# Relative-position table built on GpSimd, and mLSTM gate layout changes moved from TensorE to VectorE block transposes

A Trainium2 kernel in Tile, reviewed for correctness before it was run.

## The reference

~~~python
import math
import jax, jax.numpy as jnp
from jax import lax
import numpy as np
D_MODEL = 1024
BATCH = 1
SEQ = 256
DEPTH = 1
MLSTM_HEADS = 4
MLSTM_HEAD_DIM = 256
MLSTM_WIDTH = MLSTM_HEADS * MLSTM_HEAD_DIM
MLSTM_CONV = 4
MLSTM_CHUNK = 64
MOBA_HEADS = 8
MOBA_HEAD_DIM = 128
MOBA_WIDTH = MOBA_HEADS * MOBA_HEAD_DIM
MOBA_BLOCK = 256
MOBA_TOPK = 3
MOBA_Q_CHUNK = 32
NUM_BUCKETS = 32
REL_MAX_DISTANCE = 128
D_FF = 2816
FFN_CONV = 3
ALPHA = (2 * DEPTH) ** 0.25
BETA = (8 * DEPTH) ** -0.25
LN_EPS = 1e-5
SPLIT_SIZES = (MLSTM_WIDTH, MLSTM_WIDTH, MLSTM_WIDTH, MLSTM_WIDTH,
               MLSTM_HEADS, MLSTM_HEADS,
               MOBA_WIDTH, MOBA_WIDTH, MOBA_WIDTH,
               D_MODEL, D_MODEL)
N_IN = 4 * MLSTM_WIDTH + 2 * MLSTM_HEADS + 3 * MOBA_WIDTH + 2 * D_MODEL
MLSTM_V_START = 2 * MLSTM_WIDTH
MLSTM_F_START = 4 * MLSTM_WIDTH + MLSTM_HEADS
MOBA_V_START = 4 * MLSTM_WIDTH + 2 * MLSTM_HEADS + 2 * MOBA_WIDTH
kernel_name = "hybrid_mlstm_moba_convffn_deepnorm"
def _split_cols(t, sizes):
    idx, acc = [], 0
    for s in sizes[:-1]:
        acc += s
        idx.append(acc)
    return jnp.split(t, idx, axis=-1)
def layer_norm(x, g, b):
    xf = x.astype(jnp.float32)
    mu = xf.mean(-1, keepdims=True)
    var = jnp.square(xf - mu).mean(-1, keepdims=True)
    return ((xf - mu) * lax.rsqrt(var + LN_EPS) * g + b).astype(x.dtype)
def causal_dwconv(x, w):
    k, c = w.shape
    return lax.conv_general_dilated(
        x, w[:, None, :], window_strides=(1,), padding=((k - 1, 0),),
        dimension_numbers=("NWC", "WIO", "NWC"), feature_group_count=c)
def to_heads(t, h, d):
    b, s, _ = t.shape
    return t.reshape(b, s, h, d).transpose(0, 2, 1, 3)
def mlstm_chunkwise(q, k, v, i_pre, f_pre):
    B, H, S, Dh = q.shape
    L = MLSTM_CHUNK
    nc = S // L
    def chunks(t):
        return jnp.moveaxis(t.reshape(B, H, nc, L, *t.shape[3:]), 2, 0)
    qf = q.astype(jnp.float32)
    kf = k.astype(jnp.float32) * (Dh ** -0.5)
    vf = v.astype(jnp.float32)
    log_f = jax.nn.log_sigmoid(f_pre.astype(jnp.float32))
    log_i = i_pre.astype(jnp.float32)
    b_cum = jnp.cumsum(chunks(log_f), axis=-1)
    causal = jnp.tril(jnp.ones((L, L), dtype=bool))
    def step(carry, xs):
        C, n, m = carry
        q_c, k_c, v_c, b_c, li_c = xs
        d_intra = jnp.where(causal, b_c[..., :, None] - b_c[..., None, :] + li_c[..., None, :], -jnp.inf)
        inter = b_c + m[..., None]
        m_q = jnp.maximum(inter, d_intra.max(-1))
        w_inter = jnp.exp(inter - m_q)
        s = jnp.einsum("bhld,bhsd->bhls", q_c, k_c) * jnp.exp(d_intra - m_q[..., None])
        num = w_inter[..., None] * jnp.einsum("bhld,bhde->bhle", q_c, C) + jnp.einsum("bhls,bhse->bhle", s, v_c)
        den = w_inter * jnp.einsum("bhld,bhd->bhl", q_c, n) + s.sum(-1)
        h = num / jnp.maximum(jnp.abs(den), jnp.exp(-m_q))[..., None]
        b_last = b_c[..., -1]
        d_state = b_last[..., None] - b_c + li_c
        m_new = jnp.maximum(b_last + m, d_state.max(-1))
        w_prev = jnp.exp(b_last + m - m_new)
        w_k = jnp.exp(d_state - m_new[..., None])
        C = w_prev[..., None, None] * C + jnp.einsum("bhl,bhld,bhle->bhde", w_k, k_c, v_c)
        n = w_prev[..., None] * n + jnp.einsum("bhl,bhld->bhd", w_k, k_c)
        return (C, n, m_new), h
    init = (jnp.zeros((B, H, Dh, Dh), jnp.float32), jnp.zeros((B, H, Dh), jnp.float32),
            jnp.zeros((B, H), jnp.float32))
    _, h = lax.scan(step, init, (chunks(qf), chunks(kf), chunks(vf), b_cum, chunks(log_i)))
    return jnp.moveaxis(h, 0, 2).reshape(B, H, S, Dh)
def head_norm(h, gain):
    mu = h.mean(-1, keepdims=True)
    var = jnp.square(h - mu).mean(-1, keepdims=True)
    hn = (h - mu) * lax.rsqrt(var + LN_EPS)
    B, H, S, Dh = h.shape
    return hn.transpose(0, 2, 1, 3).reshape(B, S, H * Dh) * gain.astype(jnp.float32)
def t5_bucket(rel):
    n = jnp.maximum(rel, 0)
    max_exact = NUM_BUCKETS // 2
    nf = jnp.maximum(n, max_exact).astype(jnp.float32)
    large = max_exact + (jnp.log(nf / max_exact) / math.log(REL_MAX_DISTANCE / max_exact)
                         * (NUM_BUCKETS - max_exact)).astype(jnp.int32)
    large = jnp.minimum(large, NUM_BUCKETS - 1)
    return jnp.where(n < max_exact, n, large)
def moba_attention(q, k, v, rel_bias):
    B, H, S, Dh = q.shape
    nb = -(-S // MOBA_BLOCK)
    s_pad = nb * MOBA_BLOCK
    pad = ((0, 0), (0, 0), (0, s_pad - S), (0, 0))
    k_blocks = jnp.pad(k, pad).reshape(B, H, nb, MOBA_BLOCK, Dh)
    v_blocks = jnp.pad(v, pad).reshape(B, H, nb, MOBA_BLOCK, Dh)
    k_mean = k_blocks.astype(jnp.float32).mean(axis=3)
    topk = min(MOBA_TOPK, nb)
    scale = Dh ** -0.5
    qc = MOBA_Q_CHUNK
    blk_pos = jnp.arange(MOBA_BLOCK, dtype=jnp.int32)
    b_idx = jnp.arange(B)[:, None, None, None]
    h_idx = jnp.arange(H)[None, :, None, None]
    h_idx5 = jnp.arange(H)[None, :, None, None, None]
    def chunk(c):
        start = c * qc
        q_c = lax.dynamic_slice_in_dim(q, start, qc, axis=2)
        q_pos = start + jnp.arange(qc, dtype=jnp.int32)
        own = start // MOBA_BLOCK
        gate = jnp.einsum("bhqd,bhnd->bhqn", q_c.astype(jnp.float32), k_mean)
        gate = jnp.where(jnp.arange(nb) < own, gate, -jnp.inf)
        _, sel = lax.top_k(gate, topk)
        valid = jnp.arange(topk) < own
        k_sel = k_blocks[b_idx, h_idx, sel]
        v_sel = v_blocks[b_idx, h_idx, sel]
        k_pos = sel[..., None] * MOBA_BLOCK + blk_pos
        bias_sel = rel_bias[t5_bucket(q_pos[:, None, None] - k_pos), h_idx5].astype(jnp.float32)
        logit_sel = jnp.einsum("bhqd,bhqtkd->bhqtk", q_c, k_sel).astype(jnp.float32) * scale + bias_sel
        logit_sel = jnp.where(valid[:, None], logit_sel, -jnp.inf)
        k_own = lax.dynamic_index_in_dim(k_blocks, own, axis=2, keepdims=False)
        v_own = lax.dynamic_index_in_dim(v_blocks, own, axis=2, keepdims=False)
        rel_own = q_pos[:, None] - (own * MOBA_BLOCK + blk_pos)[None, :]
        bias_own = jnp.moveaxis(rel_bias[t5_bucket(rel_own)], -1, 0).astype(jnp.float32)
        logit_own = jnp.einsum("bhqd,bhkd->bhqk", q_c, k_own).astype(jnp.float32) * scale + bias_own
        logit_own = jnp.where(rel_own >= 0, logit_own, -jnp.inf)
        logits = jnp.concatenate([logit_sel.reshape(B, H, qc, topk * MOBA_BLOCK), logit_own], axis=-1)
        p = jax.nn.softmax(logits, axis=-1)
        p_sel = p[..., :topk * MOBA_BLOCK].reshape(B, H, qc, topk, MOBA_BLOCK).astype(v.dtype)
        p_own = p[..., topk * MOBA_BLOCK:].astype(v.dtype)
        return (jnp.einsum("bhqtk,bhqtkd->bhqd", p_sel, v_sel)
                + jnp.einsum("bhqk,bhkd->bhqd", p_own, v_own))
    outs = lax.map(chunk, jnp.arange(S // qc))
    return jnp.moveaxis(outs, 0, 2).reshape(B, H, S, Dh)
def hybrid_mixer(x, w_in, b_in, conv_qk, mlstm_norm, rel_bias, w_branch_a, w_branch_b, w_out):
    B, S, _ = x.shape
    proj = jnp.einsum("bsd,dn->bsn", x, w_in) + b_in
    q_m, k_m, v_m, o_m, i_m, f_m, q_b, k_b, v_b, g_a, g_b = _split_cols(proj, SPLIT_SIZES)
    qk = jax.nn.silu(causal_dwconv(jnp.concatenate([q_m, k_m], axis=-1), conv_qk))
    q_m, k_m = jnp.split(qk, 2, axis=-1)
    h_m = mlstm_chunkwise(to_heads(q_m, MLSTM_HEADS, MLSTM_HEAD_DIM),
                         to_heads(k_m, MLSTM_HEADS, MLSTM_HEAD_DIM),
                         to_heads(v_m, MLSTM_HEADS, MLSTM_HEAD_DIM),
                         i_m.transpose(0, 2, 1), f_m.transpose(0, 2, 1))
    y_a = (jax.nn.sigmoid(o_m.astype(jnp.float32)) * head_norm(h_m, mlstm_norm)).astype(x.dtype)
    h_b = moba_attention(to_heads(q_b, MOBA_HEADS, MOBA_HEAD_DIM),
                         to_heads(k_b, MOBA_HEADS, MOBA_HEAD_DIM),
                         to_heads(v_b, MOBA_HEADS, MOBA_HEAD_DIM), rel_bias)
    y_b = h_b.transpose(0, 2, 1, 3).reshape(B, S, MOBA_WIDTH)
    merged = (jax.nn.sigmoid(g_a) * jnp.einsum("bsw,wd->bsd", y_a, w_branch_a)
              + jax.nn.sigmoid(g_b) * jnp.einsum("bsw,wd->bsd", y_b, w_branch_b))
    return jnp.einsum("bsd,de->bse", merged, w_out)
def conv_gated_mlp(x, w_up, conv_ffn, w_down):
    u = causal_dwconv(jnp.einsum("bsd,df->bsf", x, w_up), conv_ffn)
    g, up = jnp.split(u, 2, axis=-1)
    return jnp.einsum("bsf,fd->bsd", jax.nn.silu(g) * up, w_down)
def setup_inputs(seed: int = 0) -> dict:
    key = jax.random.key(seed)
    ks = jax.random.split(key, 16)
    nrm = jax.random.normal
    x = nrm(ks[0], (BATCH, SEQ, D_MODEL), jnp.float32)
    col_scale = jnp.ones((N_IN,), jnp.float32)
    col_scale = col_scale.at[MLSTM_V_START:MLSTM_V_START + MLSTM_WIDTH].set(BETA)
    col_scale = col_scale.at[MOBA_V_START:MOBA_V_START + MOBA_WIDTH].set(BETA)
    w_in = nrm(ks[1], (DEPTH, D_MODEL, N_IN), jnp.float32) * (D_MODEL ** -0.5) * col_scale
    b_in = 0.02 * nrm(ks[2], (DEPTH, N_IN), jnp.float32)
    b_in = b_in.at[:, MLSTM_F_START:MLSTM_F_START + MLSTM_HEADS].add(
        jnp.linspace(3.0, 6.0, MLSTM_HEADS, dtype=jnp.float32))
    conv_qk = nrm(ks[3], (DEPTH, MLSTM_CONV, 2 * MLSTM_WIDTH), jnp.float32) * (MLSTM_CONV ** -0.5)
    mlstm_norm = 1.0 + 0.02 * nrm(ks[4], (DEPTH, MLSTM_WIDTH), jnp.float32)
    rel_bias = 0.1 * nrm(ks[5], (NUM_BUCKETS, MOBA_HEADS), jnp.float32)
    w_branch_a = nrm(ks[6], (DEPTH, MLSTM_WIDTH, D_MODEL), jnp.float32) * (MLSTM_WIDTH ** -0.5)
    w_branch_b = nrm(ks[7], (DEPTH, MOBA_WIDTH, D_MODEL), jnp.float32) * (MOBA_WIDTH ** -0.5)
    w_out = nrm(ks[8], (DEPTH, D_MODEL, D_MODEL), jnp.float32) * (D_MODEL ** -0.5) * BETA
    ln1_g = 1.0 + 0.02 * nrm(ks[9], (DEPTH, D_MODEL), jnp.float32)
    ln1_b = 0.02 * nrm(ks[10], (DEPTH, D_MODEL), jnp.float32)
    w_up = nrm(ks[11], (DEPTH, D_MODEL, 2 * D_FF), jnp.float32) * (D_MODEL ** -0.5)
    conv_ffn = nrm(ks[12], (DEPTH, FFN_CONV, 2 * D_FF), jnp.float32) * (FFN_CONV ** -0.5)
    w_down = nrm(ks[13], (DEPTH, D_FF, D_MODEL), jnp.float32) * (D_FF ** -0.5) * BETA
    ln2_g = 1.0 + 0.02 * nrm(ks[14], (DEPTH, D_MODEL), jnp.float32)
    ln2_b = 0.02 * nrm(ks[15], (DEPTH, D_MODEL), jnp.float32)
    return {"x": x, "w_in": w_in, "b_in": b_in, "conv_qk": conv_qk, "mlstm_norm": mlstm_norm,
            "rel_bias": rel_bias, "w_branch_a": w_branch_a, "w_branch_b": w_branch_b,
            "w_out": w_out, "ln1_g": ln1_g, "ln1_b": ln1_b, "w_up": w_up, "conv_ffn": conv_ffn,
            "w_down": w_down, "ln2_g": ln2_g, "ln2_b": ln2_b}
def reference(x, w_in, b_in, conv_qk, mlstm_norm, rel_bias, w_branch_a, w_branch_b, w_out,
              ln1_g, ln1_b, w_up, conv_ffn, w_down, ln2_g, ln2_b):
    for l in range(DEPTH):
        mix = hybrid_mixer(x, w_in[l], b_in[l], conv_qk[l], mlstm_norm[l], rel_bias,
                           w_branch_a[l], w_branch_b[l], w_out[l])
        x = layer_norm(ALPHA * x + mix, ln1_g[l], ln1_b[l])
        ffn = conv_gated_mlp(x, w_up[l], conv_ffn[l], w_down[l])
        x = layer_norm(ALPHA * x + ffn, ln2_g[l], ln2_b[l])
    return x
_drawn_inputs = setup_inputs
def setup_inputs(seed=0):
    import zlib
    import numpy as np
    out = dict(_drawn_inputs(seed))
    spreads = {}
    factors = {'mlstm_norm': 24.868,
     'rel_bias': 24.701,
     'ln1_g': 2.737,
     'ln1_b': 2.814,
     'ln2_g': 8.261,
     'ln2_b': 8.244}
    for name, (base, spread) in spreads.items():
        noise = np.random.default_rng([zlib.crc32(name.encode()), seed]).standard_normal(out[name].shape)
        drawn = base * np.exp(spread * noise) if base else spread * noise
        out[name] = __import__('jax').numpy.asarray(drawn.astype(out[name].dtype))
    for name, factor in factors.items():
        out[name] = (out[name] * factor).astype(out[name].dtype)
    return out
~~~

## The kernel before

This version passed the check below.

Parts that the change does not touch are left out, as marked.

~~~python
import math
from contextlib import ExitStack
import numpy as np
import concourse.bass as bass
import concourse.tile as tile
from concourse import mybir
from concourse._compat import with_exitstack
F32 = mybir.dt.float32
F32R = mybir.dt.float32r
BF16 = mybir.dt.bfloat16
AF = mybir.ActivationFunctionType
ALU = mybir.AluOpType
PSUM = bass.MemoryType.PSUM
DRAM = bass.MemoryType.DRAM
P = 128
S = 256
D = 1024
KT = D // P
NG = 4
D_FF = 2816
NF = D_FF // P
NB = 32
REL_MAX = 128
ALPHA = 2.0 ** 0.25
EPS = 1e-5
ATT_SCALE = 128.0 ** -0.5
NEG = -1.0e30
LTOE = 384
WCOLS = KT * 264 + 64
V_BQM, V_BKM, V_BQB, V_BKB, V_BVB, V_BGA, V_BGB = 0, 8, 16, 24, 32, 40, 48
V_CQK, V_NORM, V_LN1G, V_LN1B, V_CFF = 56, 120, 128, 136, 144
NV = V_CFF + 3 * 2 * NF
O_QM, O_KM, O_VM, O_O, O_I, O_F = 0, 1024, 2048, 3072, 4096, 4100
O_QB, O_KB, O_VB, O_GA, O_GB = 4104, 5128, 6152, 7176, 8200
# ... lines 35 to 55 left out
class Kernel:
    def __init__(self, ctx, tc, wst, wif, xt, x, vec, rows, bif, rel, ident, onehot, out):
        self.ctx, self.tc, self.nc = ctx, tc, tc.nc
        self.wst, self.wif_d, self.xt_d, self.x_d, self.vec_d = wst, wif, xt, x, vec
# ... lines 60 to 64 left out
    def load(self, s):
        if s >= len(self.order):
            return
        t = self.stream.tile([P, 2048], F32, tag="raw", name=f"raw{s}", bufs=3)
# ... lines 69 to 71 left out
    def split_into(self, wh, wl, raw):
        self.nc.scalar.copy(wh, raw)
        self.nc.vector.tensor_sub(wl, raw, wh.bitcast(F32))
    def split(self, s):
        for f in self.split_parts(s):
            f()
    def split_parts(self, s):
# ... lines 79 to 84 left out
        else:
            wh = self.stream.tile([P, WCOLS], F32R, tag="wh", name=f"wh{s}", bufs=3)
            wl = self.stream.tile([P, WCOLS], F32R, tag="wl", name=f"wl{s}", bufs=3)
# ... lines 88 to 90 left out
        wh, wl = (t[:, a - e:a + 2048 + z + 2 * last] for t in (wh, wl))
        edges = sorted({0, 256 if e else 0, 512 if s == 4 else 0, 2048 if self.order[s][0] == "up" and self.order[s][1] >= 6 else 1024, 2048 - n, 2048})
        cuts = [(*(t[:, self.col(s, b):self.col(s, b) + d - b] for t in (wh, wl)), raw[:, b:d])
                for b, d in zip(edges, edges[1:])]
        self.w[s] = (wh, wl)
        if last:
            self.summed[self.order[s][1] - (NF // 2 - 3)] = s, raw
        return [lambda c=c: self.split_into(*c) for c in cuts]
    def row_sums(self, n):
        s, raw = self.summed[n]
# ... lines 101 to 103 left out
    def split_sums(self, n):
        s, _ = self.summed.pop(n)
        a = self.col(s, D)
        wh, wl = (bass.AP(t.tensor, t.offset + D, [list(t.ap[0]), [a, 2], [1, 2]]) for t in self.w[s])
        self.split_into(wh, wl, self.sums[:, n])
    def col(self, s, c):
        e, z, n, _ = odd(*self.order[s])
        return c + (e if c >= 256 else 0) + (z if c >= 2048 - n else 0)
    def mm3(self, ps, ah, al, bh, bl, start, stop, first=None, only=(0, 1, 2)):
        a = (ah if first is None else first, ah, al)
        b = (bh, bl, bh)
        for i in only:
            self.nc.tensor.matmul(ps, a[i], b[i], start=start and i == 0, stop=stop and i == 2)
    def mm_feat(self, s, ps, xh, xl, mid=None):
        wh, wl = self.w.pop(s)
        _, _, n, first = odd(*self.order[s])
        ks = list(range(KT))
        for i, j in enumerate((1, 0) if first and n == P else (0, 1)):
            if i and mid:
                mid()
            js = ks[-1:] + ks[:-1] if first and 256 - n <= j * P else ks
            for k in js:
                a = self.col(s, k * 256 + j * P)
                self.mm3(ps[:, j, :], wh[:, a:a + P], wl[:, a:a + P], xh[:, k, :], xl[:, k, :], k == js[0],
                         k == js[-1])
    def mm_tok(self, s, ps, xh, xl, toks=(0, 1), kouter=False, ks=range(KT), first=None, only=(0, 1, 2),
               ends=(0, KT - 1)):
        todo = [(k, t) for k in ks for t in toks] if kouter else [(k, t) for t in toks for k in ks]
        for k, t in todo:
            c = slice(t * P, (t + 1) * P)
            a = self.col(s, k * 256)
            wh, wl = (w[:, a:a + 256] for w in self.w[s])
            self.mm3(ps[t], xh[:, k, c], xl[:, k, c], wh, wl, k == ends[0], k == ends[1],
                     first if (k, t) == todo[0] else None, only)
    def ps_main(self, name):
        return self.psum.tile([P, 2, 256], F32, tag="mm", name=name, bufs=3)
    def ps_side(self, shape, name):
        return self.psum.tile(shape, F32, tag="sd", name=name, bufs=5)
    def run(self):
        tc, nc, ctx = self.tc, self.nc, self.ctx
        const = ctx.enter_context(tc.tile_pool(name="const", bufs=1))
        self.stream = ctx.enter_context(tc.tile_pool(name="stream", bufs=3))
        self.psum = ctx.enter_context(tc.tile_pool(name="psum", bufs=1, space=PSUM))
        dram = ctx.enter_context(tc.tile_pool(name="dram", bufs=1, space=DRAM))
        self.const = const
        ctx.enter_context(tc.manual_schedule())
        y_cm = tc.tile_pool(name="y", bufs=1, side="right")
        yp = y_cm.__enter__()
        mix_cm = tc.tile_pool(name="mix", bufs=1)
        mp = mix_cm.__enter__()
        self.yp, self.mp = yp, mp
        pre_cm = tc.tile_pool(name="pre", bufs=1)
        self.xp = xp = pre_cm.__enter__()
        warm = xp.tile([P, 512], BF16, name="warm")
        nc.vector.memset(warm, 0.0)
        wps = self.ps_side([P, 512], "warm_ps")
        for i in range(8):
            nc.tensor.matmul(wps, warm[:, :P], warm, start=True, stop=True)
        xraw = xp.tile([P, KT, S], F32, tag="xraw", name="xraw")
        xth = mp.tile([P, KT, S], F32R, name="xth")
        xtl = mp.tile([P, KT, S], F32R, name="xtl")
        self.xth, self.xtl = xth, xtl
        bo = xp.tile([P, D], F32, name="bo")
        self.bvm = mp.tile([P, D], F32, name="bvm")
        bif = xp.tile([P, 8], F32, name="bif")
        ident = const.tile([P, P], F32, name="ident")
        vec = const.tile([P, NV], F32, name="vec")
        rel = xp.tile([2 * NB, 8], F32, name="rel")
        onehot = xp.tile([2 * NB, S], F32, name="onehot")
        self.wif = xp.tile([P, KT, 8], F32, name="wif")
        self.xfirst = mp.tile([P, P + 16], F32R, name="xfirst")[:, 16:]
        sga = yp.tile([P, KT, S], F32, name="sga")
        self.sg = {"ga": sga, "gb": yp.tile([P, KT, S], F32, name="sgb")}
        yah, yal = (yp.tile([P, KT * S + 64], F32R, name=n) for n in ("yah", "yal"))
        self.yah, self.yal = (t[:, 0:KT * S].rearrange("p (k s) -> p k s", k=KT) for t in (yah, yal))
        self.ybh = yp.tile([P, KT, S], F32R, name="ybh")
        self.ybl = yp.tile([P, KT, S], F32R, name="ybl")
        self.sigo = sigo = mp.tile([P, 2, D], F32, name="sigo")
        self.ident, self.vec = ident, vec
        raw = [self.stream.tile([P, 2048], F32, tag="raw", name=f"raw{s}", bufs=3) for s in range(2)]
        raw += [self.sg["gb"].rearrange("p k s -> p (k s)"), sigo.rearrange("p k s -> p (k s)")]
        whl = [tuple(self.stream.tile([P, WCOLS], F32R, tag=n, name=f"{n}{s}", bufs=3) for n in ("wh", "wl"))
# ... lines 186 to 191 left out
        pieces = {0: 1, 1: 1, 2: 1, 3: 1, 4: 2, 6: 2}
        for k, (s, c) in enumerate(cut):
            dma(xraw[:, k], self.xt_d[:, k])
            for t in (2, 3, s) if k < 2 else (2, s, 3):
                if t == s:
                    dma(raw[s][:, c], self.wst[s, :, c])
                elif k in pieces:
                    d = slice(k * 256, (k + pieces[k]) * 256)
                    dma(raw[t][:, d], self.wst[t, :, d])
                if t == 3 and k == 0:
                    nc.gpsimd.dma_start(self.wif, self.wif_d)
            if k == 3:
                dma(brow.rearrange("p (a d) -> p a d", a=2), self.rows_d[0:2, :].unsqueeze(0))
                dma(bif, self.bif_d.to_broadcast([P, 8]))
        nc.gpsimd.partition_broadcast(bo, brow[:, 0:D])
        nc.gpsimd.partition_broadcast(self.bvm, brow[:, D:2 * D])
        twice = (2, NB)
        small = [(vec, self.vec_d), (ident, self.ident_d)]
        for t, d in ((rel, self.rel_d.unsqueeze(0).to_broadcast([*twice, 8])),
                     (onehot, self.onehot_d[:, 0:S].unsqueeze(0).to_broadcast([*twice, S]))):
            small.append((t, d))
        v3 = [t.rearrange("p (k f) -> p k f", k=KT) for t in whl[3]]
        for k, (s, c) in enumerate(cut):
            self.split_into(xth[:, k], xtl[:, k], xraw[:, k])
            if k == 0:
                nc.gpsimd.tensor_copy(self.xfirst, xth[:, 0, 0:P])
            n = pieces.get(k, 0)
            d = slice(k * 256, (k + n) * 256)
            if n:
                self.split_into(whl[2][0][:, d], whl[2][1][:, d], raw[2][:, d])
            if k >= 2:
                self.split_into(whl[s][0][:, c], whl[s][1][:, c], raw[s][:, c])
            if k == 0:
                self.split_into(v3[0][:, :, 256:264], v3[1][:, :, 256:264], self.wif)
            if n:
                self.split_into(*(t[:, k:k + n, 0:256] for t in v3),
                                raw[3][:, d].rearrange("p (k f) -> p k f", k=n))
            if k < 2:
                self.split_into(whl[s][0][:, c], whl[s][1][:, c], raw[s][:, c])
        both = xp.tile([2 * NB, 8], F32R, name="relhl")
        oneh = self.ybl.rearrange("p k s -> p (k s)")[0:2 * NB, 0:S]
        def rel_split():
            nc.scalar.copy(both, rel)
            nc.scalar.copy(oneh, onehot)
            nc.vector.tensor_sub(both[NB:], rel[NB:], both[NB:].bitcast(F32))
        self.step_o(whl, bo)
        for s in range(4, 9):
            if s == 7:
                self.split(4)
            self.load(s)
            if s < 6:
                for _ in range(2):
                    dma(*small.pop(0))
        g = nc.gpsimd
        self.hl = {n: (mp.tile([P, 2, S], F32R, name=n + "h"), mp.tile([P, 2, S], F32R, name=n + "l"))
                   for n in ("qm", "km", "kb")}
        self.qb = [mp.tile([P, 2, P], d, name=f"qb{n}") for n, d in (("h", F32R), ("l", F32R), ("f", F32))]
        self.kbf = mp.tile([P, 2, P], F32, name="kbf")
        self.vb = [mp.tile([P, S], d, name=f"vb{n}") for n, d in (("h", F32R), ("l", F32R), ("f", F32))]
        self.vmh = mp.tile([P, 2, 258], F32R, name="vmh")
        self.vml = mp.tile([P, 2, 258], F32R, name="vml")
# ... lines 253 to 255 left out
        self.cbuf = mp.tile([P, 2, S + 3], F32, name="cbuf")
        for j in range(2):
            g.memset(self.cbuf[:, j, 0:3], 0.0)
        self.nM = mp.tile([P, S], F32, name="nM")
        self.nMb = mp.tile([P, S], F32, name="nMb")
        self.toe = mp.tile([P, 2, S], F32, name="toe")
        self.cv = {n: mp.tile([P, 2, S], F32, name="cv" + n) for n in ("qm", "km")}
        self.ones4 = xp.tile([4, 2 * S], F32, name="ones4")
        g.memset(self.ones4[:, 0:S], 1.0)
        g.memset(self.ones4[:, S:2 * S], 0.0)
        self.mhalf = const.tile([P, 2], F32, name="mhalf")
        for j in range(2):
            g.memset(self.mhalf[:, j:j + 1], -0.5)
        N = len(self.order)
        self.start_g = {}
        for s, (kind, i) in enumerate(self.order):
            if kind == "qm":
                self.start_g[i] = s
        self.pst = {}
        self.rel_bias_expand(both, oneh, rel_split)
        self.gates_schedule(bif)
        for gi in range(NG):
            self.group_schedule(gi)
        self.table = dram.tile([8, LTOE], F32, name="table")
        self.mrows = dram.tile([4, S], F32, name="mrows")
        att_cm = tc.tile_pool(name="att", bufs=1)
        post_cm = tc.tile_pool(name="post", bufs=1)
        mg_cm = tc.tile_pool(name="merged", bufs=1)
        ffn_cm = tc.tile_pool(name="ffn", bufs=1)
        ahead_cm = tc.tile_pool(name="ahead", bufs=1, side="right")
        first = {k: self.order.index((k, 0)) for k in ("wa", "wo", "up")}
        for f in [self.gate_sums] + self.o_sums:
            f()
        self.split(5)
        for s, (kind, i) in list(enumerate(self.order))[4:]:
            if s == 10:
                pre_cm.__exit__(None, None, None)
                self.open_att(att_cm.__enter__())
            if s == first["wa"]:
                self.elem_work(s)
                att_cm.__exit__(None, None, None)
# ... lines 297 to 299 left out
                self.mgh = mg.tile([P, KT, S], F32R, name="mgh")
                self.mgl = mg.tile([P, KT, S], F32R, name="mgl")
            if s == first["wo"]:
# ... lines 303 to 305 left out
                for j in range(2):
                    self.extra[first["up"] + j] = tuple(
                        zp.tile([P, 2112], F32R, name=f"ahead{n}{j}") for n in "hl")
            if s == first["up"]:
# ... lines 310 to 312 left out
                self.fp.tile([P, 24], F32, name="gap")
            late = s == first["up"]
            self.elem_work(s, [] if late else self.split_parts(s + 2))
            self.load(s + 5)
            if s in (first["wo"], first["wo"] + 1):
                self.split(s + 4)
            getattr(self, "step_" + kind)(s, i)
            for f in self.side_pe.pop(s, []):
                f()
            if late:
                self.split(s + 2)
        self.finish()
        ahead_cm.__exit__(None, None, None)
        ffn_cm.__exit__(None, None, None)
        post_cm.__exit__(None, None, None)
    def elem_work(self, s, split=()):
        work = self.evac.pop(s - 1, [])
        work = (list(work) if isinstance(work, (list, tuple)) else [work]) + self.side_elem.pop(s, [])
        work = self.mixed.pop(s, lambda w: w)(work)
        split = list(split)
        for f in work:
            if f is not None:
                f()
            elif split:
                split.pop(0)()
        for f in split:
            f()
    def open_att(self, ap):
        self.ap = ap
        self.pt = [(ap.tile([P, 2, P], F32R, name=f"pth{i}"), ap.tile([P, 2, P], F32R, name=f"ptl{i}"),
                    ap.tile([P, P], F32, name=f"ptf{i}")) for i in range(2)]
    def backward(self, t):
        return bass.AP(t.tensor, t.offset + S - 1, [list(t.ap[0]), [-1, S]])
    def load_band(self, g):
        t = self.table[2 * g:2 * g + 2, 1:S + 1].unsqueeze(0)
        rows = bass.AP(t.tensor, t.offset, [[1, P], *t.ap[1:]])
        self.nc.gpsimd.dma_start(self.toe, rows)
    def step_o(self, whl, bo):
        nc = self.nc
        mm = nc.tensor.matmul
        banks = [[self.ps_side([P, 512], f"ps_o0{t}") for t in "ab"]]
        banks += [[t.rearrange("p a b -> p (a b)")[:, 0:n] for t in (self.ps_main(f"ps_o{c}a"),
                                                                   self.ps_side([P, 2, 256], f"ps_o{c}b"))]
                  for c, n in ((2, 256), (3, 264))]
        self.psg = banks[2]
        def rows(k):
            a, b = (t[:, k % 4 * 512:k % 4 * 512 + 512] for t in whl[k // 4])
            for i, n in ((1, 256), (2, 264), (0, 0)) if k < 2 else ((1, 256), (0, 0), (2, 264)):
                yield (banks[i], *((t[:, k * n:k * n + n] for t in whl[i + 1]) if i else (a, b)))
        for k in range(KT):
            def go(ps, x, w, start, stop):
                for t in range(2):
                    mm(ps[t], x[:, k, t * P:(t + 1) * P], w, start=start and k == 0, stop=stop and k == KT - 1)
            for ps, wh, wl in rows(k):
                go(ps, self.xth, wh, True, False)
                go(ps, self.xtl, wh, False, False)
                go(ps, self.xth, wl, False, True)
        cols = [slice(0, 512), slice(512, 768), slice(768, D)]
        def add(i, t):
# ... lines 372 to 379 left out
    def step_conv(self, s, n, g):
        nc = self.nc
        ps = self.ps_main(f"ps_{n}{g}")
        self.mm_feat(s, ps, self.xth, self.xtl)
        vb = (V_BQM if n == "qm" else V_BKM) + 2 * g
        ct = (0 if n == "qm" else 8) + 2 * g
        buf, cv = self.cbuf, self.cv[n]
        vec = self.vec
        def tap(t, j):
            c = V_CQK + t * 16 + ct + j
            return vec[:, c:c + 1]
        def taps():
            for j in range(2):
                nc.scalar.activation(buf[:, j, 3:], ps[:, j, :], AF.Identity, bias=vec[:, vb + j:vb + j + 1])
            for j in range(2):
                nc.scalar.activation(cv[:, j, :], buf[:, j, 3:], AF.Copy, scale=tap(3, j))
            for t in (2, 1, 0):
                for j in range(2):
                    nc.vector.scalar_tensor_tensor(cv[:, j, :], buf[:, j, t:t + S], tap(t, j), cv[:, j, :],
                                                   op0=ALU.mult, op1=ALU.add)
        def act():
            for m in ("qm", "km"):
                nc.scalar.activation(self.cv[m], self.cv[m], AF.Silu)
            for m in ("qm", "km"):
                self.split_into(*self.hl[m], self.cv[m])
        self.evac[s] = [taps, None, None, act] if n == "km" else [taps]
    def step_qm(self, s, g, *a):
        self.step_conv(s, "qm", g)
    def step_km(self, s, g, *a):
        self.step_conv(s, "km", g)
    def step_qb(self, s, g, *a):
        ps = self.ps_main(f"ps_qb{g}")
        self.mm_feat(s, ps, self.xth, self.xtl)
        h, l, f = self.qb
        self.evac[s] = lambda: self.split_heads(ps, V_BQB + 2 * g, slice(P, S), h, l, f)
    def step_kb(self, s, g, *a):
        ps = self.ps_main(f"ps_kb{g}")
        self.mm_feat(s, ps, self.xth, self.xtl)
        h, l = self.hl["kb"]
        self.evac[s] = lambda: self.split_heads(ps, V_BKB + 2 * g, slice(0, S), h, l, self.kbf)
    def split_heads(self, ps, voff, part, h, l, f):
        nc = self.nc
        bias = [self.vec[:, voff + j:voff + j + 1] for j in range(2)]
        for j in range(2):
            nc.scalar.activation(h[:, j, :], ps[:, j, part], AF.Identity, bias=bias[j])
        for j in range(2):
            nc.scalar.activation(f[:, j, :], ps[:, j, 0:P], AF.Identity, bias=bias[j])
        for j in range(2):
            nc.vector.scalar_tensor_tensor(l[:, j, :], ps[:, j, part], bias[j], h[:, j, :].bitcast(F32),
                                           op0=ALU.add, op1=ALU.subtract)
    def step_vm(self, s, g, *a):
# ... lines 431 to 433 left out
        tmp = self.mp.tile([P, 2, 256], F32, tag="vtmp", name=f"vtmp{g}")
        def add():
            row = self.bvm[:, g * 256:(g + 1) * 256].unsqueeze(1).to_broadcast([P, 2, 256])
            nc.vector.tensor_add(tmp, ps, row)
        def cut():
            self.split_into(self.vmh[:, :, 0:256], self.vml[:, :, 0:256], tmp)
        self.evac[s] = [add, cut]
    def step_vb(self, s, g, *a):
        nc = self.nc
        ps = self.ps_main(f"ps_vb{g}")
        self.mm_tok(s, [ps[:, 0, :], ps[:, 1, :]], self.xth, self.xtl, first=self.xfirst if g == NG - 1 else None)
        h, l, f = self.vb
        def evac():
            self.split_into(h, l, ps[:, 0, :])
            nc.scalar.copy(f, ps[:, 1, :])
        self.evac[s] = evac
    def step_gate(self, s, n, g, voff):
# ... lines 451 to 453 left out
        def evac():
            for j in range(2):
                b = self.vec[:, voff + 2 * g + j:voff + 2 * g + j + 1]
                nc.scalar.activation(self.sg[n][:, 2 * g + j, :], ps[:, j, :], AF.Identity, bias=b)
        self.evac[s] = evac
    def step_ga(self, s, g, *a):
        self.step_gate(s, "ga", g, V_BGA)
    def step_gb(self, s, g, *a):
        self.step_gate(s, "gb", g, V_BGB)
    def rel_bias_expand(self, rel, onehot, split):
        nc = self.nc
        st = {}
        def pe():
            st["ps"] = ps = self.ps_side([8, S], "ps_rel")
            nc.tensor.matmul(ps, rel, onehot, start=True, stop=True)
        def elem():
            ev = self.xp.tile([8, LTOE], F32, name="ev")
            nc.vector.tensor_scalar(ev[:, P:LTOE], self.backward(st["ps"]), 1.0 / ATT_SCALE, None, op0=ALU.mult)
            nc.vector.memset(ev[:, 0:P], NEG)
            nc.gpsimd.dma_start(self.table, ev)
            self.load_band(0)
        self.side_elem.setdefault(4, []).append(split)
        self.mixed[4] = lambda w: w[-1:] + w[:-1]
        self.side_pe.setdefault(4, []).append(pe)
        self.side_elem.setdefault(5, []).append(elem)
    def gates_schedule(self, bif):
        nc, mp = self.nc, self.xp
        st = {}
        v = nc.vector
        def e0():
            gt = mp.tile([P, 2, 8], F32, name="gt")
            for t in range(2):
                v.tensor_add(gt[:, t, :], self.psg[t][:, 256:264], bif)
            st["gt"] = gt
        def p0():
            ps = self.ps_side([4, 2, S], "ps_gt")
            for w in range(2):
                for t in range(2):
                    nc.tensor.transpose(ps[:, w, t * P:(t + 1) * P], st["gt"][:, t, 4 * w:4 * w + 4], self.ident)
            st["ps"] = ps
        def e1():
            ps = st["ps"]
            big = mp.tile([P, KT, S], F32, tag="xraw", name="gates")
            fs, t1, F, G, M, nFM, nM = (big[0:4, k, :] for k in range(7))
            v.tensor_copy(fs, ps[:, 1, :])
            v.scalar_tensor_tensor(t1, fs, -1.0, fs, op0=ALU.mult, op1=ALU.min)
            st["g"] = fs, t1, F, G, M, nFM, nM
        def e1a():
            t1 = st["g"][1]
            nc.scalar.activation(t1, t1, AF.Exp)
            nc.scalar.activation(t1, t1, AF.Ln, bias=1.0)
        def e1b():
            fs, t1, F, G, M, nFM, nM = st["g"]
            one = self.ones4[:, 0:S]
            v.scalar_tensor_tensor(fs, fs, 0.0, t1, op0=ALU.min, op1=ALU.subtract)
            v.tensor_tensor_scan(F, one, fs, 0.0, op0=ALU.mult, op1=ALU.add)
        def e1c():
            fs, t1, F, G, M, nFM, nM = st["g"]
            v.tensor_sub(G, st["ps"][:, 0, :], F)
            v.tensor_tensor_scan(M, self.ones4[:, S:2 * S], G, 0.0, op0=ALU.max, op1=ALU.max)
        def e1d():
            fs, t1, F, G, M, nFM, nM = st["g"]
            v.tensor_scalar(self.nM[0:4, :], M, -1.0, None, op0=ALU.mult)
            v.scalar_tensor_tensor(nFM, F, -1.0, M, op0=ALU.mult, op1=ALU.subtract)
            st.update(G=G, nFM=nFM)
            nc.sync.dma_start(self.mrows, self.nM[0:4, :])
        def p1():
            ps = self.ps_side([P, 2, 2, 4], "ps_gc")
            for w, n in enumerate(("G", "nFM")):
                for t in range(2):
                    nc.tensor.transpose(ps[:, w, t, :], st[n][:, t * P:(t + 1) * P], self.ident[0:4, 0:4])
            st["gc"] = ps
        def e2():
            self.gcol = self.const.tile([P, 2, 4], F32, name="gcol")
            self.floor = self.const.tile([P, 2, 4], F32, name="floor")
            nc.scalar.copy(self.gcol, st["gc"][:, 0])
            self.floor_exp = lambda: nc.scalar.activation(self.floor, st["gc"][:, 1], AF.Exp)
        b = self.start_g[0]
        self.gate_sums = e0
        self.side_pe.setdefault(b, []).append(p0)
        self.mixed[b + 1] = lambda w: w[0:1] + [e1, None, None] + w[1:] + [e1a]
        self.mixed[b + 2] = lambda w: w + [e1b, None, e1c, None, e1d]
        self.side_pe.setdefault(b + 5, []).append(p1)
        self.gate_cols = e2
    def group_schedule(self, g):
        nc = self.nc
        v, a = nc.vector, nc.scalar
        st = {}
        b = self.start_g[g]
        def row_m():
            nc.sync.dma_start(self.nMb, self.mrows[g:g + 1, :].to_broadcast([P, S]))
        def pe_s():
            qh, ql = self.hl["qm"]
            kh, kl = self.hl["km"]
            pss = self.ps_side([P, 2, S], f"pss{g}")
            for k in range(2):
                self.mm3(pss[:, 1, :], kh[:, k, 0:P], kl[:, k, 0:P], qh[:, k, :], ql[:, k, :], k == 0, k == 1)
            for k in range(2):
                nc.tensor.matmul(pss[:, 0, P:], self.cv["km"][:, k, P:], self.cv["qm"][:, k, P:],
                                 start=k == 0, stop=k == 1)
            st["pss"] = pss
        def el_w():
            if g == 0:
                self.gate_cols()
            wt = self.ap.tile([P, 3, P], F32, tag="wt", name=f"wt{g}")
            psw = self.nMb
            a.activation(wt[:, 0, :], psw[:, P:], AF.Exp, bias=self.gcol[:, 1, g:g + 1])
            a.activation(wt[:, 1:3, :], psw, AF.Exp, bias=self.gcol[:, 0, g:g + 1])
            nc.gpsimd.affine_select(wt[:, 0:2, :], wt[:, 0:2, :], pattern=[[0, 2], [1, P]], base=0,
                                    channel_multiplier=-1, compare_op=ALU.is_ge, fill=0.0)
            st["wt"] = wt
        def el_s():
            sp = st["wt"]
            src = st["pss"].rearrange("p t c -> p (t c)")[:, P:]
            v.scalar_tensor_tensor(sp.rearrange("p t c -> p (t c)"), src, 1.0 / 16.0,
                                   sp.rearrange("p t c -> p (t c)"), op0=ALU.mult, op1=ALU.mult)
            sph = self.ap.tile([P, 3, P], F32R, tag="sph", name=f"sph{g}")
            spl = self.ap.tile([P, 3, P], F32R, tag="spl", name=f"spl{g}")
            a.copy(sph, sp)
            st["sp"] = (sph, spl)
            st["spf"] = sp
# ... lines 575 to 577 left out
        def pe_n():
            sph, spl = st["sp"]
            n0 = self.ps_side([P, 258], f"psn0_{g}")
            n1 = self.ps_side([P, 258], f"psn1_{g}")
            vh, vl = self.vmh, self.vml
            self.mm3(n0, sph[:, 1, :], spl[:, 1, :], vh[:, 0, :], vl[:, 0, :], True, True)
            self.mm3(n1, sph[:, 2, :], spl[:, 2, :], vh[:, 0, :], vl[:, 0, :], True, False)
            self.mm3(n1, sph[:, 0, :], spl[:, 0, :], vh[:, 1, :], vl[:, 1, :], False, True)
            st["n"] = (n0, n1)
        def el_n1():
            mv = self.ap.tile([P, 2, 2], F32, tag="mv", name=f"mv{g}")
            den = self.ap.tile([P, 2], F32, tag="den", name=f"den{g}")
            scl = self.ap.tile([P, 2], F32, tag="scl", name=f"scl{g}")
            yt = self.ap.tile([P, 2, S], F32, tag="yt", name=f"yt{g}")
            bs = self.ap.tile([P, 2, 6], F32, tag="bs", name=f"bs{g}")
            n = st["n"]
            T = range(2)
            for t in T:
                v.bn_stats(bs[:, t, :], n[t][:, 0:S])
            for t in T:
                v.tensor_scalar(den[:, t:t + 1], n[t][:, S:S + 1], -1.0, None, op0=ALU.mult)
            for t in T:
                v.scalar_tensor_tensor(den[:, t:t + 1], n[t][:, S:S + 1], self.floor[:, t, g:g + 1], den[:, t:t + 1],
                                       op0=ALU.max, op1=ALU.max)
            for t in T:
# ... lines 603 to 605 left out
        def el_n1b():
            mv, den, scl, yt = st["nn"]
            n = st["n"]
            for t in range(2):
                v.scalar_tensor_tensor(yt[:, t, :], n[t][:, 0:S], mv[:, t, 0:1],
                                       self.sigo[:, t, g * S:(g + 1) * S], op0=ALU.subtract, op1=ALU.mult)
                if t == 0:
                    v.tensor_mul(scl, mv[:, :, 1], den)
            v.tensor_mul(scl, scl, den)
            v.tensor_scalar(scl, scl, EPS, None, op0=ALU.add)
            nc.gpsimd.tensor_tensor(scl, scl, self.mhalf, op=ALU.pow)
            st["yt"], st["scl"], st["den"] = yt, scl, den
        def el_n2():
# ... lines 619 to 622 left out
        def pe_y():
            psy = self.ps_side([P, 2, S], f"psy{g}")
            for j in range(2):
                for t in range(2):
                    nc.tensor.transpose(psy[:, j, t * P:(t + 1) * P], st["yt"][:, t, j * P:(j + 1) * P], self.ident)
            st["psy"] = psy
        def el_y():
            for j in range(2):
                c = 2 * g + j
                gain = self.vec[:, V_NORM + c:V_NORM + c + 1]
                a.activation(self.yah[:, c, :], st["psy"][:, j, :], AF.Copy, scale=gain)
                v.scalar_tensor_tensor(self.yal[:, c, :], st["psy"][:, j, :], gain, self.yah[:, c, :].bitcast(F32),
                                       op0=ALU.mult, op1=ALU.subtract)
        def pe_l(i):
            qh, ql, qf = self.qb
# ... lines 638 to 648 left out
        def el_l(i):
            h = 2 * g + i
            ps = st["l", i]
            lg = self.ap.tile([P, 3, P], F32, tag="lg", name=f"lg{h}", bufs=2)
            mx = self.ap.tile([P, 2], F32, tag="mx", name=f"mx{h}", bufs=2)
            sm = self.ap.tile([P, 2], F32, tag="sm", name=f"sm{h}", bufs=2)
# ... lines 655 to 728 left out
    def open_post(self, pp):
        nc = self.nc
        self.pp = pp
        self.xtok = pp.tile([P, 2, D], F32, name="xtok")
        nc.gpsimd.dma_start(self.xtok, self.x_d.rearrange("(t p) d -> p t d", p=P))
        self.load_ln_rows(0)
        self.x1 = pp.tile([P, 2, D], F32, name="x1")
        self.x1h = pp.tile([P, KT, S], F32R, name="x1h")
        self.x1l = pp.tile([P, KT, S], F32R, name="x1l")
    def load_ln_rows(self, i):
        self.lnrow = []
        for j in range(2):
            t = self.pp.tile([P, D], F32, tag=f"lnrow{j}", name=f"lnrow{i}{j}")
# ... lines 742 to 766 left out
    def step_wo(self, s, c, *a):
# ... lines 768 to 776 left out
        def mm(t, cc, ks=range(KT)):
            self.mm_tok(w0 + cc, [self.dst[0][cc], self.dst[1][cc]], self.mgh, self.mgl, toks=(t,), ks=ks)
        def pre(t, cols, bank):
            self.ln_part(self.st[t], self.xtok[:, t, :], self.acc[t][bank], cols)
        if c == 0:
# ... lines 782 to 812 left out
    def ln_tiles(self, name):
        pp = self.pp
        return {"r": pp.tile([P, D], F32, tag="lnr", name="r" + name, bufs=2),
                "bs": pp.tile([P, 3, 6], F32, tag="lnbs", name="bs" + name, bufs=2),
                "mv": pp.tile([P, 2], F32, tag="lnmv", name="mv" + name, bufs=2),
                "rs": pp.tile([P, 1], F32, tag="lnrs", name="rs" + name, bufs=2), "n": 0}
    def ln_part(self, st, res, acc, cols):
        v = self.nc.vector
        c = slice(*cols)
# ... lines 822 to 824 left out
    def ln_scale(self, st):
# ... lines 826 to 828 left out
        nc.gpsimd.tensor_tensor(st["rs"], st["rs"], self.mhalf[:, 0:1], op=ALU.pow)
    def ln_apply(self, out, st, cols):
        self.ln_center(st, cols)
        self.ln_gain(out, st, cols)
    def ln_center(self, st, cols):
        v = self.nc.vector
        for c in cols:
            v.scalar_tensor_tensor(st["r"][:, c], st["r"][:, c], st["mv"][:, 0:1], self.lnrow[0][:, c],
                                   op0=ALU.subtract, op1=ALU.mult)
    def ln_gain(self, out, st, cols):
        v = self.nc.vector
        for c in cols:
# ... lines 841 to 857 left out
    def step_up(self, s, i, *a):
# ... lines 859 to 861 left out
        if i < 2:
# ... lines 863 to 878 left out
            tu = self.fp.tile([P, 2, 2, S], F32, name="tu")
            def copy():
                for j in range(2):
                    self.nc.scalar.copy(tu[:, j], self.pt_up[j])
# ... lines 883 to 902 left out
    def up_evac(self, i, get_ps):
# ... lines 904 to 908 left out
        def conv():
            ps = get_ps()
            cu = st["cu"] = pp.tile([P, 2, S], F32, tag="cu", name=f"cu{i}", bufs=3)
# ... lines 912 to 918 left out
        def gate():
            cu = st["cu"]
            hh = pp.tile([P, S], F32R, tag="hh", name=f"hh{i}", bufs=6)
            hl = pp.tile([P, S], F32R, tag="hlo", name=f"hl{i}", bufs=6)
# ... lines 923 to 934 left out
    def step_dn(self, s, d, *a):
        nc = self.nc
        if d == 0:
# ... lines 938 to 941 left out
            self.sums = self.fp.tile([P, 3, 2, 2], F32, name="sums")
            nc.gpsimd.memset(self.sums, 0.0)
            self.few = self.fp.tile([P, 8], F32, name="few")
            self.unit = self.fp.tile([P, P], F32R, name="unit")
            self.res = [self.fp.tile([P, 256], F32R, name=f"res{n}") for n in "hl"]
            self.quarter = self.ps_side([P, 256], "ffn12")
        d0 = NF // 2 - 3
        def mm(dd, kk, t, ps, cols, fresh=0, more=False):
            b = self.col(self.order.index(("dn", dd)), kk * D)
            w = [x[:, b + cols[0]:b + cols[1]] for x in self.w[self.order.index(("dn", dd))]]
# ... lines 952 to 1007 left out
    def finish(self):
        nc, v, g, act = self.nc, self.nc.vector, self.nc.gpsimd, self.nc.scalar
        r, c = self.st[1]["r"], self.x1[:, 0, :]
        junk = self.fp.tile([P, 512], F32, name="junk")
# ... lines 1012 to 1046 left out
_INS = ["wst", "wif", "xt", "x", "vec", "rows", "bif", "rel", "ident", "onehot"]
def _buckets(n):
    half = NB // 2
    nf = np.maximum(n, half).astype(np.float32)
    large = half + (np.log(nf / np.float32(half)) / math.log(REL_MAX / half) * (NB - half)).astype(np.int32)
    return np.where(n < half, n, np.minimum(large, NB - 1))
def _layout(w_in, b_in, conv_qk, mlstm_norm, rel_bias, w_branch_a, w_branch_b, w_out, ln1_g, ln1_b, w_up, conv_ffn,
            w_down, ln2_g, ln2_b, x):
    def cols(w, off, n=256):
        return w[:, off:off + n].reshape(KT, P, n).transpose(1, 0, 2).reshape(P, KT * n)
    start = {"o": O_O, "qm": O_QM, "km": O_KM, "vm": O_VM, "qb": O_QB, "kb": O_KB, "vb": O_VB, "ga": O_GA, "gb": O_GB}
# ... lines 1058 to 1092 left out
def kernel(**inputs):
# ... lines 1094 to 1100 left out
    for name in _INS:
        a = np.ascontiguousarray(lay[name])
        arrays[f"in_{name}_dram"] = a
        args.append(nc.dram_tensor(f"in_{name}_dram", a.shape, mybir.dt.from_np(a.dtype), kind="ExternalInput").ap())
    args.append(nc.dram_tensor("out_0_dram", (1, S, D), F32, kind="ExternalOutput").ap())
# ... lines 1106 to 1110 left out
~~~

## The change

The change takes two small preparatory jobs off TensorE and out of PSUM. The relative-bias table is no longer a one-hot matmul: the [8, 32] bias is loaded head-major, and GpSimd fills each run of equal buckets with one broadcast multiply before storing the table. The gate pre-activations are turned into rows, and the finished gate values back into columns, by VectorE 32×32 block transposes with GpSimd copies that gather or scatter the four partition quadrants. Both jobs start earlier and free several side PSUM banks.

~~~diff
--- before.py
+++ after.py
@@ -167,10 +167,9 @@
         self.bvm = mp.tile([P, D], F32, name="bvm")
         bif = xp.tile([P, 8], F32, name="bif")
         ident = const.tile([P, P], F32, name="ident")
         vec = const.tile([P, NV], F32, name="vec")
-        rel = xp.tile([2 * NB, 8], F32, name="rel")
-        onehot = xp.tile([2 * NB, S], F32, name="onehot")
+        rel = xp.tile([8, NB], F32, name="rel")
         self.wif = xp.tile([P, KT, 8], F32, name="wif")
         self.xfirst = mp.tile([P, P + 16], F32R, name="xfirst")[:, 16:]
         sga = yp.tile([P, KT, S], F32, name="sga")
         self.sg = {"ga": sga, "gb": yp.tile([P, KT, S], F32, name="sgb")}
@@ -204,13 +203,9 @@
                 dma(brow.rearrange("p (a d) -> p a d", a=2), self.rows_d[0:2, :].unsqueeze(0))
                 dma(bif, self.bif_d.to_broadcast([P, 8]))
         nc.gpsimd.partition_broadcast(bo, brow[:, 0:D])
         nc.gpsimd.partition_broadcast(self.bvm, brow[:, D:2 * D])
-        twice = (2, NB)
-        small = [(vec, self.vec_d), (ident, self.ident_d)]
-        for t, d in ((rel, self.rel_d.unsqueeze(0).to_broadcast([*twice, 8])),
-                     (onehot, self.onehot_d[:, 0:S].unsqueeze(0).to_broadcast([*twice, S]))):
-            small.append((t, d))
+        small = [(vec, self.vec_d), (ident, self.ident_d), (rel, self.rel_d.rearrange("b h -> h b"))]
         v3 = [t.rearrange("p (k f) -> p k f", k=KT) for t in whl[3]]
         for k, (s, c) in enumerate(cut):
             self.split_into(xth[:, k], xtl[:, k], xraw[:, k])
             if k == 0:
@@ -227,21 +222,15 @@
                 self.split_into(*(t[:, k:k + n, 0:256] for t in v3),
                                 raw[3][:, d].rearrange("p (k f) -> p k f", k=n))
             if k < 2:
                 self.split_into(whl[s][0][:, c], whl[s][1][:, c], raw[s][:, c])
-        both = xp.tile([2 * NB, 8], F32R, name="relhl")
-        oneh = self.ybl.rearrange("p k s -> p (k s)")[0:2 * NB, 0:S]
-        def rel_split():
-            nc.scalar.copy(both, rel)
-            nc.scalar.copy(oneh, onehot)
-            nc.vector.tensor_sub(both[NB:], rel[NB:], both[NB:].bitcast(F32))
         self.step_o(whl, bo)
         for s in range(4, 9):
             if s == 7:
                 self.split(4)
             self.load(s)
             if s < 6:
-                for _ in range(2):
+                for _ in range(2 if s == 4 else 1):
                     dma(*small.pop(0))
         g = nc.gpsimd
         self.hl = {n: (mp.tile([P, 2, S], F32R, name=n + "h"), mp.tile([P, 2, S], F32R, name=n + "l"))
                    for n in ("qm", "km", "kb")}
@@ -271,21 +260,22 @@
         for s, (kind, i) in enumerate(self.order):
             if kind == "qm":
                 self.start_g[i] = s
         self.pst = {}
-        self.rel_bias_expand(both, oneh, rel_split)
+        self.table = dram.tile([8, LTOE], F32, name="table")
+        self.mrows = dram.tile([4, S], F32, name="mrows")
         self.gates_schedule(bif)
+        self.gate_sums()
+        self.rel_bias_expand(rel)
         for gi in range(NG):
             self.group_schedule(gi)
-        self.table = dram.tile([8, LTOE], F32, name="table")
-        self.mrows = dram.tile([4, S], F32, name="mrows")
         att_cm = tc.tile_pool(name="att", bufs=1)
         post_cm = tc.tile_pool(name="post", bufs=1)
         mg_cm = tc.tile_pool(name="merged", bufs=1)
         ffn_cm = tc.tile_pool(name="ffn", bufs=1)
         ahead_cm = tc.tile_pool(name="ahead", bufs=1, side="right")
         first = {k: self.order.index((k, 0)) for k in ("wa", "wo", "up")}
-        for f in [self.gate_sums] + self.o_sums:
+        for f in self.o_sums:
             f()
         self.split(5)
         for s, (kind, i) in list(enumerate(self.order))[4:]:
             if s == 10:
@@ -459,83 +449,79 @@
     def step_ga(self, s, g, *a):
         self.step_gate(s, "ga", g, V_BGA)
     def step_gb(self, s, g, *a):
         self.step_gate(s, "gb", g, V_BGB)
-    def rel_bias_expand(self, rel, onehot, split):
-        nc = self.nc
-        st = {}
-        def pe():
-            st["ps"] = ps = self.ps_side([8, S], "ps_rel")
-            nc.tensor.matmul(ps, rel, onehot, start=True, stop=True)
-        def elem():
-            ev = self.xp.tile([8, LTOE], F32, name="ev")
-            nc.vector.tensor_scalar(ev[:, P:LTOE], self.backward(st["ps"]), 1.0 / ATT_SCALE, None, op0=ALU.mult)
-            nc.vector.memset(ev[:, 0:P], NEG)
-            nc.gpsimd.dma_start(self.table, ev)
-            self.load_band(0)
-        self.side_elem.setdefault(4, []).append(split)
-        self.mixed[4] = lambda w: w[-1:] + w[:-1]
-        self.side_pe.setdefault(4, []).append(pe)
-        self.side_elem.setdefault(5, []).append(elem)
+    def rel_bias_expand(self, rel):
+        g = self.nc.gpsimd
+        ev = self.xp.tile([8, LTOE], F32, name="ev")
+        g.memset(ev[:, 0:P], NEG)
+        bucket = _buckets(np.arange(S))
+        one = int(np.argmax(bucket[1:] == bucket[:-1]))
+        runs = [(0, one, 0)]
+        for b in range(one, NB):
+            d = np.flatnonzero(bucket == b)
+            runs.append((int(d[0]), int(d[-1]) + 1, b))
+        for lo, hi, b in runs:
+            src = rel[:, b:b + 1].to_broadcast([8, hi - lo]) if lo else rel[:, 0:hi]
+            g.tensor_scalar(ev[:, P + lo:P + hi], src, 1.0 / ATT_SCALE, None, op0=ALU.mult)
+        g.dma_start(self.table, ev)
+        self.load_band(0)
     def gates_schedule(self, bif):
         nc, mp = self.nc, self.xp
         st = {}
-        v = nc.vector
+        v, g = nc.vector, nc.gpsimd
         def e0():
-            gt = mp.tile([P, 2, 8], F32, name="gt")
+            big = mp.tile([P, KT, S], F32, tag="xraw", name="gates")
+            g.memset(big[:, 7, :], 0.0)
+            g.memset(big[0:32, 0:6:5, :], 0.0)
+            gt, gx = big[:, 7, 0:P], big[:, 7, P:2 * P]
+            g4 = gt.rearrange("p (t w c) -> p t w c", t=2, w=2)
             for t in range(2):
-                v.tensor_add(gt[:, t, :], self.psg[t][:, 256:264], bif)
-            st["gt"] = gt
-        def p0():
-            ps = self.ps_side([4, 2, S], "ps_gt")
-            for w in range(2):
-                for t in range(2):
-                    nc.tensor.transpose(ps[:, w, t * P:(t + 1) * P], st["gt"][:, t, 4 * w:4 * w + 4], self.ident)
-            st["ps"] = ps
+                v.tensor_add(g4[:, t, :, 0:4], self.psg[t][:, 256:264].rearrange("p (w c) -> p w c", w=2),
+                             bif.rearrange("p (w c) -> p w c", w=2))
+            v.transpose(gx, gt)
+            for j in range(4):
+                src = gx[32 * j:32 * j + 4, :].rearrange("p (t w c) -> p w t c", t=2, w=2)
+                dst = big[0:4, 0:4:3, :].rearrange("p w (t j c) -> p w t j c", t=2, j=4)[:, :, :, j, :]
+                g.tensor_copy(dst, src)
+            st["g"] = G, t1, F, fs, M, nFM = [big[0:4, k, :] for k in range(6)]
+            st["big"] = big
         def e1():
-            ps = st["ps"]
-            big = mp.tile([P, KT, S], F32, tag="xraw", name="gates")
-            fs, t1, F, G, M, nFM, nM = (big[0:4, k, :] for k in range(7))
-            v.tensor_copy(fs, ps[:, 1, :])
+            G, t1, F, fs, M, nFM = st["g"]
             v.scalar_tensor_tensor(t1, fs, -1.0, fs, op0=ALU.mult, op1=ALU.min)
-            st["g"] = fs, t1, F, G, M, nFM, nM
         def e1a():
             t1 = st["g"][1]
             nc.scalar.activation(t1, t1, AF.Exp)
             nc.scalar.activation(t1, t1, AF.Ln, bias=1.0)
         def e1b():
-            fs, t1, F, G, M, nFM, nM = st["g"]
+            G, t1, F, fs, M, nFM = st["g"]
             one = self.ones4[:, 0:S]
             v.scalar_tensor_tensor(fs, fs, 0.0, t1, op0=ALU.min, op1=ALU.subtract)
             v.tensor_tensor_scan(F, one, fs, 0.0, op0=ALU.mult, op1=ALU.add)
         def e1c():
-            fs, t1, F, G, M, nFM, nM = st["g"]
-            v.tensor_sub(G, st["ps"][:, 0, :], F)
+            G, t1, F, fs, M, nFM = st["g"]
+            v.tensor_sub(G, G, F)
             v.tensor_tensor_scan(M, self.ones4[:, S:2 * S], G, 0.0, op0=ALU.max, op1=ALU.max)
         def e1d():
-            fs, t1, F, G, M, nFM, nM = st["g"]
+            G, t1, F, fs, M, nFM = st["g"]
             v.tensor_scalar(self.nM[0:4, :], M, -1.0, None, op0=ALU.mult)
             v.scalar_tensor_tensor(nFM, F, -1.0, M, op0=ALU.mult, op1=ALU.subtract)
-            st.update(G=G, nFM=nFM)
             nc.sync.dma_start(self.mrows, self.nM[0:4, :])
-        def p1():
-            ps = self.ps_side([P, 2, 2, 4], "ps_gc")
-            for w, n in enumerate(("G", "nFM")):
-                for t in range(2):
-                    nc.tensor.transpose(ps[:, w, t, :], st[n][:, t * P:(t + 1) * P], self.ident[0:4, 0:4])
-            st["gc"] = ps
-        def e2():
-            self.gcol = self.const.tile([P, 2, 4], F32, name="gcol")
-            self.floor = self.const.tile([P, 2, 4], F32, name="floor")
-            nc.scalar.copy(self.gcol, st["gc"][:, 0])
-            self.floor_exp = lambda: nc.scalar.activation(self.floor, st["gc"][:, 1], AF.Exp)
+        def e1e():
+            big = st["big"]
+            for w, k in enumerate((0, 5)):
+                v.transpose(big[0:32, 1 + w, :], big[0:32, k, :])
+            cols = self.const.tile([P, 2, 2, 4], F32, name="gcol")
+            for j in range(4):
+                src = big[0:32, 1:3, :].rearrange("p w (t j c) -> p w t j c", t=2, j=4)[:, :, :, j, 0:4]
+                g.tensor_copy(cols[32 * j:32 * j + 32], src)
+            self.gcol = cols[:, 0]
+            self.floor = cols[:, 1]
+            self.floor_exp = lambda: nc.scalar.activation(self.floor, self.floor, AF.Exp)
         b = self.start_g[0]
         self.gate_sums = e0
-        self.side_pe.setdefault(b, []).append(p0)
         self.mixed[b + 1] = lambda w: w[0:1] + [e1, None, None] + w[1:] + [e1a]
-        self.mixed[b + 2] = lambda w: w + [e1b, None, e1c, None, e1d]
-        self.side_pe.setdefault(b + 5, []).append(p1)
-        self.gate_cols = e2
+        self.mixed[b + 2] = lambda w: w + [e1b, None, e1c, None, e1d, e1e]
     def group_schedule(self, g):
         nc = self.nc
         v, a = nc.vector, nc.scalar
         st = {}
@@ -552,10 +538,8 @@
                 nc.tensor.matmul(pss[:, 0, P:], self.cv["km"][:, k, P:], self.cv["qm"][:, k, P:],
                                  start=k == 0, stop=k == 1)
             st["pss"] = pss
         def el_w():
-            if g == 0:
-                self.gate_cols()
             wt = self.ap.tile([P, 3, P], F32, tag="wt", name=f"wt{g}")
             psw = self.nMb
             a.activation(wt[:, 0, :], psw[:, P:], AF.Exp, bias=self.gcol[:, 1, g:g + 1])
             a.activation(wt[:, 1:3, :], psw, AF.Exp, bias=self.gcol[:, 0, g:g + 1])
~~~

## The check

The check is the build for the chip, then a run in the instruction-level simulator with its race detector on. The run must end, and the outputs must be finite and agree with the reference within bounds. The ways it can end:

A. it passes
B. a data race: two accesses to the same memory (SBUF, PSUM or DRAM) that nothing orders, a PSUM bank conflict among them
C. a semaphore race: a wait that different increments can meet, or an increment or clear that is not ordered with a wait and can change what the wait sees
D. deadlock or hang: instructions wait on each other for ever, whether the build finds the cycle, the simulator stops, or the run times out
E. NaN or inf turns up in an output or on the way
F. wrong values: finite, but they differ from the reference by more than the check allows
G. a read of memory that was never written or still holds another tile's data, or an access out of bounds
H. the build refuses the kernel: no space, an operand or instruction that the hardware rules do not allow, or a check of the builder such as low-precision accumulation
I. the chip stops the program with an error

## The review, before the run

**Table contents.** `load_band` reads index `1 + p + x`, and `ev[:, 0:P]` is NEG. Causality therefore puts distance 0 at index P, ascending from there. The old path reached that through `backward`; the new one writes `ev[:, P + lo:P + hi]` directly. `_buckets` gives 0..16 for distances 0..16 and bucket 16 again at 17, so `one` is 16. The first run copies `rel[:, 0:16]`. Buckets 16..31 begin at distances 16, 19, 21, 24 and so on, and the last covers 113..255. None is empty and all are contiguous, so all 384 columns of `ev` are written. `self.table` is now created before its immediate use.

**Gate rows (`e0`).** Column `t*64 + w*32 + c` of `gt` holds gate w, head c, token `t*128 + p`. Blockwise, `gx[32j+c, t*64+w*32+r]` is token `t*128+32j+r`. The copy sends w=0 and w=1 to planes 0 and 3 (`0:4:3`) at column `t*128 + j*32 + r`. These planes are G and fs in the new unpacking, so token order is right.

**Gate columns (`e1e`).** Transposing planes 0 and 5 leaves `out[r, 32b+c]` with b = 4t+j. The copy to `cols[32*j:32*j+32]` puts token `t*128+p` at `[p, w, t, c]`. That matches `self.gcol[:, 1, g:g+1]` and `self.floor[:, t, g:g+1]`.

**Uninitialised reads.** Plane 7 is cleared on 128 partitions. Planes 0 and 5 (`0:6:5`) are cleared on rows 0..31, so rows 4..31 are zero when transposed. The outputs overwrite planes 1 and 2 (t1 and F), whose last readers, `e1b` to `e1d`, come earlier on VectorE.

**Slot reuse.** `gates` takes the `xraw` slot earlier than before. Every `xraw` read shown is in the prologue `split_into` loop, which precedes it. The `pre` pool closes at s == 10; `e1e` runs at b+2 = 6.

**Ordering.** Memset, add, transpose, copy and later vector work all touch tracked tiles. On GpSimd, the second memset and the copies overlap on plane 0, a tracked write-after-write. GpSimd now waits for `step_o`, but the GpSimd work that precedes those sums is issued earlier, so no cycle forms.

**Schedule lists.** `mixed[4]` goes together with its only side item. At b+1, `w[1:]` is empty if no other work is queued there, and harmless. Removing `ps_rel`, `ps_gt` and `ps_gc` only lowers demand on the five `sd` slots.

**In-place exp.** `floor_exp` now overwrites its own input, so a second call would corrupt it. Its call is not shown. The old form held a PSUM bank until the call, which points to a single use in group 0. `gcol` is set before `el_w`, which needs the pool opened at s == 10.

**Operand rules.** Partition starts are 0, 32, 64 and 96, with 4 or 32 rows. Access patterns have at most three free dimensions. GpSimd reads only SBUF; each add has one PSUM input. The transposes have both dimensions divisible by 32, as the Trainium skill's DMA page requires.

**Least trust.** The load `self.rel_d.rearrange("b h -> h b")` has a last-dimension step of 8 elements. The Trainium skill's DMA page says such a pattern becomes one descriptor per element. Here that is 256 four-byte pieces: slow but legal, unless the builder demands an explicit permission. The stepped slices and the quadrant-shifting GpSimd copies are the other build risks. `onehot` stays a declared but unread input.

**Numerics.** The bias is now exact fp32 instead of a hi/lo product, and the transposes only move data.

Chances: A 79%, B 3%, C 1%, D 2%, E 1%, F 4%, G 2%, H 7%, I 1%.

Forecast: A

## The result

The version passed the check. It also gave the right result on a Trainium2 chip.

## Which parts matter

Each of these was run through the same check:

- the change without its part at lines 171 to 172 (from `rel = xp.tile([2 * NB, 8], F32, name="rel")`) of the kernel before: was refused by the build ("AssertionError: in_.size() = 256, out.size() = 512 in_.shape = (8, 32), out.shape = (64, 8) /   line 1092, in kernel: tile_hybrid_layer(tc, *args) /   line 1019, in tile_hybrid_layer: Kernel(ctx, tc, *args).run()")

## Why

The version builds, runs clean in the simulator and gives the right result on the chip. Only one part was tested by removal. The rest of this account follows from reading the code.

**The bias load and its tile belong together.** With the old declarations restored, the build stopped: `in_.shape = (8, 32), out.shape = (64, 8)`, 256 elements against 512. So `rel = xp.tile([8, NB], ...)` must match `self.rel_d.rearrange("b h -> h b")`. The full version shows that the build accepts the head-major load, the doubtful item with a last-dimension step of 8.

**Table contents.** The first adjacent equal buckets are at distances 16 and 17, so `one` is 16 and the run `(0, 16, 0)` copies 16 distinct columns. Buckets 16 to 31 then fill the rest, the last from 113 to 255. Together with `g.memset(ev[:, 0:P], NEG)`, all 384 columns are written before `g.dma_start(self.table, ev)`. The largest index `load_band` reads is 1 + 127 + 255 = 383. Columns in reverse order would give finite wrong biases (not run).

**Creation order.** `rel_bias_expand` now uses `self.table` when called, no longer from a deferred function. Moving the `self.table` line above the call is therefore needed; in the old place the attribute would not exist (not run). `self.mrows` is still used only in the deferred `e1d` and the later row loads. Three small loads remain, and `range(2 if s == 4 else 1)` pops exactly three.

**Gate rows.** After `v.transpose(gx, gt)`, row 32j+c, column t·64+w·32+r holds gate w, head c, token t·128+32j+r. The copy puts w=0 in plane 0 and w=1 in plane 3, which the new unpacking calls G and fs. Keeping the old order `fs, t1, F, G` would swap the input and forget gates (not run).

**Cells nobody fills.** Each 32-column block of `gt` gets four sums. `g.memset(big[:, 7, :], 0.0)` covers the other 28. In `e1e` the transposes read 32 rows while only four hold gates; `g.memset(big[0:32, 0:6:5, :], 0.0)` covers planes 0 and 5. Without these clears the transposes would read cells this tile had never written (not run).

**Overwritten planes.** `e1e` writes planes 1 and 2, t1 and F. It is appended after `e1d`, F's last reader, on the same engine. Placed before `e1d`, it would spoil nFM and read plane 5 too early (not run).

**Slot and order.** `gates` takes the `xraw` slot in `e0`, after the `split_into` loop that holds the printed reads of `xraw`. `e0` waits on matmuls of `step_o`, which are earlier in code. Nothing in the printed `step_o` needs the later GpSimd work, so no cycle is visible. Waits between GpSimd, VectorE and ScalarE follow from Tile's tracking of `big`, `ev` and `cols`.

**Columns back.** Block 4t+j of a transposed plane is copied to `cols[32 * j:32 * j + 32]`, giving `[p, w, t, c]`. That is the indexing of `self.gcol[:, 1, g:g+1]` and `self.floor[:, t, g:g+1]`.

**Not settled.** `floor_exp` now works in place, and a second call would exponentiate twice. Its call is not printed; the right values are consistent with a single call. The value of `start_g[0]` is not printed either. No run isolates the clears, the slot reuse or the transposes.

## On a chip

The Trainium skill's page "GPSIMD Engine Reference" says that program order does not order the eight Q7 cores against each other. The code clears plane 0 on GpSimd and later overwrites rows 0 to 3 with four copies, three of whose sources start at other partitions. The page's measured case is a read after another core's write; whether these overwrites need a wait, and which wait Tile places, is not shown. The stated right result on a Trainium2 chip covers this for that run, and nothing shown speaks of speed.

## The review in hindsight

The forecast A was right. The step that decided it was working the two transposes through index by index ("token order is right") and pairing each wide read with its clear, rows 4..31 of planes 0 and 5 included. The place named as least trusted, the rearranged load, was accepted by the build. The run with a part removed concerns that same load, from the side of its tile shape, which the review did not discuss.

At least two statements rest on lines that are not printed: "`e1e` runs at b+2 = 6" takes `start_g[0]` to be 4, and "`w[1:]` is empty" takes it that no other work is queued there. Neither is needed. `e1d` already used the same pool in the same list, and extra items would only sit between `e1` and `e1a`.

The in-place `floor_exp` was rightly flagged as open, since its call is not printed.

## What to carry to other kernels

When a load changes its view of the source, change the destination tile in the same edit: here the old tile shape was refused by the build with 256 elements against 512. A VectorE transpose works in separate 32×32 blocks, so write out the index of one element through the transpose and the regrouping copies. When only part of a block carries data, find the line that writes the rest of it.
